# A change to a kernel

A Trainium2 kernel in raw Bass. Each change is traced through the code before it is run; then its result is given, and at the end why.

## The inputs

From the reference program:

~~~python
D_MODEL = 1024
BATCH = 1
SEQ = 256
DEPTH = 2
DEC_BATCH = 1
DEC_SEQ = 64
PAST_LEN = 256
CHUNK = 64
EPS = 1e-6
F32 = jnp.float32
D_RNN = 512
RNN_BLOCKS = 8
RNN_BLOCK = D_RNN // RNN_BLOCKS
CONV_W = 4
LRU_C = 8.0
D_POOL = 512
POOL_WINDOWS = (2, 4, 8, 16)
POOL_GROUPS = 4
POOL_GROUP = D_POOL // POOL_GROUPS
POOL_HIST = 15
N_HEADS = 8
HEAD_DIM = 64
ROT_DIM = HEAD_DIM // 4
ROPE_THETA = 500000.0
D_ATT = N_HEADS * 2 * HEAD_DIM
Q_BLOCK = 128
N_BRANCH = 3
IN_COLS = 2 * D_RNN + D_POOL + 3 * D_ATT + N_BRANCH * D_MODEL
PEER_HEADS = 8
D_KEY = 256
N_KEYS = 128
N_EXPERTS = N_KEYS * N_KEYS
PEER_TOPK = 16
PEER_BLOCK = 256
kernel_name = 'hybrid_rglru_pool_diffattn_peer_stream_step'
~~~

The reference program's inputs, by name, type and shape:

~~~text
x_prompt: float32 [1, 256, 1024]
x_sample: float32 [1, 64, 1024]
cache_k: float32 [2, 1, 256, 8, 2, 64]
cache_v: float32 [2, 1, 256, 8, 128]
state_conv: float32 [2, 1, 3, 512]
state_lru: float32 [2, 1, 512]
state_pool: float32 [2, 1, 15, 512]
norm1_g: float32 [2, 1024]
w_in: float32 [2, 1024, 7680]
conv_w: float32 [2, 4, 512]
conv_b: float32 [2, 512]
lru_wa: float32 [2, 8, 64, 64]
lru_ba: float32 [2, 512]
lru_wx: float32 [2, 8, 64, 64]
lru_bx: float32 [2, 512]
lru_L: float32 [2, 512]
pool_w: float32 [2, 4, 128, 128]
pool_scale: float32 [2, 512]
lam_q1: float32 [2, 64]
lam_k1: float32 [2, 64]
lam_q2: float32 [2, 64]
lam_k2: float32 [2, 64]
subln_g: float32 [2, 128]
proj_a: float32 [2, 512, 1024]
proj_b: float32 [2, 512, 1024]
proj_c: float32 [2, 1024, 1024]
w_out: float32 [2, 1024, 1024]
norm2_g: float32 [2, 1024]
peer_wq: float32 [2, 1024, 2048]
peer_subkeys: float32 [2, 2, 128, 128]
peer_u: float32 [2, 16384, 1024]
peer_v: float32 [2, 16384, 1024]
final_g: float32 [1024]
~~~

## The kernel

This version passes the check below. Parts that the changes do not touch are left out, as marked.

~~~python
from contextlib import ExitStack
import numpy as np
import concourse.bass as bass
from concourse import mybir
F32 = mybir.dt.float32
U32 = mybir.dt.uint32
ALU = mybir.AluOpType
ACT = mybir.ActivationFunctionType
AX_X = mybir.AxisListType.X
P = 128
DEPTH, D_MODEL, SEQ, DEC_SEQ, PAST = 2, 1024, 256, 64, 256
TOK = SEQ + DEC_SEQ
TILES = 3
TOKD = TILES * P
# ... lines 15 to 17 left out
CONV_W, POOL_HIST, CHUNK = 4, 15, 64
HEADS, HD = 8, 64
HW = 2 * HD
ROT = HD // 8
# ... lines 22 to 28 left out
FAR = -1e30
LOW = -3e38
SCALE = HD ** -0.5
CONV_HIST = CONV_W - 1
XA_S = CONV_HIST + SEQ
XA_W = XA_S + CONV_HIST + DEC_SEQ
XC_W = XA_W - CONV_HIST
XQ_S = POOL_HIST + SEQ
XQ_W = XQ_S + POOL_HIST + DEC_SEQ
# ... lines 38 to 88 left out
    def __init__(self, sem, per_layer, unit=1, start=0):
        self.sem, self.per_layer, self.unit, self.start = sem, per_layer, unit, start
    def at(self, l, n):
        return self.sem, (l * self.per_layer + n) * self.unit + self.start
def build(nc, x_prompt, x_sample, cache_k, cache_v, state_conv, state_lru, state_pool,
# ... lines 94 to 100 left out
    with ctx:
# ... lines 102 to 104 left out
        def signal(name, per_layer, unit=1, start=0):
            s = Signal(ctx.enter_context(nc.semaphore(name)), per_layer, unit, start)
            if start:
                started.append(s)
            return s
# ... lines 110 to 114 left out
            def cut(*shape, at=None):
                n = int(np.prod(shape))
                a = used[0] if at is None else at
                assert a + n <= size, (name, a, n)
                used[0] = a + n
                v = t[:, a:a + n]
                names = "abc"[:len(shape)]
                if len(shape) > 1:
                    v = v.rearrange(f"p ({' '.join(names)}) -> p {' '.join(names)}",
                                    **{names[i]: shape[i] for i in range(len(shape))})
                return v
            return cut
        X = sb("X", [P, TILES, D_MODEL])
        HT = sb("HT", [P, KC, TOKD])
        GC = sb("GC", [P, ROW_UV])
        G = GC[:, 0:D_MODEL]
        def two(a):
            return a.rearrange("p (k n) -> p k n", k=2)
        cut = parts("YT_SALL", 16 * TOK)
# ... lines 134 to 139 left out
        cut = parts("WQKV_E", 2 * KC * 3 * HW)
# ... lines 141 to 143 left out
        HN0 = cut(D_MODEL)
        STG = cut(2, NK)
        STG2 = cut(2, NK)
        CAND = cut(TOPK, TOPK)
        CAND2 = cut(TOPK, TOPK)
        UVX = cut(ROW_UV)
        cut = parts("MIX_RINGS", 8 * ROW_UV)
        MIX = cut(8, ROW_UV)
        HN = [HN0, MIX[:, 0, 0:D_MODEL], MIX[:, 0, D_MODEL:ROW_UV]]
        WF = [W[:, i].rearrange("p c n -> p (c n)") for i in range(SLOTS)]
        UV = [MIX[:, i, :] for i in range(1, 5)] + [UVX] + [MIX[:, i, :] for i in (5, 6, 7)] + [WF[i] for i in (2, 4, 3, 1)]
        OUTW = [two(x).rearrange("p k (c n) -> p k c n", c=KC) for x in (MIX[:, 1, :], MIX[:, 2, :], UVX, MIX[:, 0, :])]
        WQ012 = [MIX[:, i, :].rearrange("p (k c n) -> p k c n", k=2, c=KC) for i in (5, 6, 7)]
        XA = cut(RC, XA_W, at=0)
        XC = cut(RC, XC_W)
        RG = cut(RC, XC_W)
        IG = cut(RC, XC_W)
        DEC = cut(RC, XC_W)
        XQ = cut(RC, XQ_W)
        S1 = cut(RC, XQ_W)
        S2 = cut(RC, XQ_W)
        OALL = cut(TILES, HEADS, HW)
        ZH = cut(2, TILES * 3 * HW)
        ZH = [ZH[:, i, :].rearrange("p (t n) -> p t n", t=TILES) for i in range(2)]
        SUMS = [(S1, S2)[c % 2][:, c, :] for c in range(RC)]
        POOL_PARTS = ((POOL_HIST, SEQ, 0), (XQ_S + POOL_HIST, DEC_SEQ, SEQ))
        MT = cut(KC, 2 * P, at=0)
# ... lines 171 to 177 stand in the diff
        PTA = cut(3 * P)
        PTB = cut(3 * P)
        SQ = cut(TILES, HW)
        rows = cut(D_RNN, at=10672)
        SKR = cut(2, NK)
        LAMV = cut(4, HD)
        POOLW = cut(RC, P)
        PT = sb("PT", [P, RC, NROW])
        nsp = sb("nsp", [P, RC])
        spt = sb("spt", [P, 3, RC])
        SKT = sb("SKT", [P, 2, NK])
        BDA = sb("BDA", [P, RC, P])
        BDX = sb("BDX", [P, RC, P])
        SO = sb("SO", [P, RC, P])
        SOT = sb("SOT", [P, D_RNN])
        LD = sb("LD", [P, 2])
        LE = sb("LE", [P, 2])
        neg_lam = sb("neg_lam", [P, 1])
        LCON = sb("LCON", [P, 3])
        SUBG = sb("SUBG", [P, 1])
        QS = sb("QS", [P, 2, TOKD])
        ident = sb("ident", [P, P])
        twins = sb("twins", [P, P])
        eps_c = sb("eps_c", [P, 1])
        iota16 = sb("iota16", [P, TOPK])
        ROTT = sb("ROTT", [P, TILES, 2, ROT])
        PINV = sb("PINV", [P, 4, TOK])
# ... lines 205 to 211 left out
        CV = [CKV[:, i, 1] for i in range(2)]
        DG = GC[:, D_MODEL:D_MODEL + N_DG * CHUNK].rearrange("p (n c) -> p n c", n=N_DG)
        SG = sb("SG", [P, N_BRANCH, REST])
        HOT = sb("HOT", [P, 2, TOPK * TOPK])
        rot_a = sb("rot_a", [P, 4, TILES, 4, ROT])
        mxs = sb("mxs", [P, TILES, 2])
        nb = sb("nb", [P, TILES, 2])
        sme = sb("sme", [P, TILES, 2])
        rec = sb("rec", [P, TILES, 2])
        MX = sb("MX", [P, 2, TOPK])
        IX = sb("IX", [P, 2, TOPK], U32)
        IXF = sb("IXF", [P, 2, TOPK])
        BS = sb("BS", [P, TOPK])
        BC = sb("BC", [P, TOPK], U32)
        CI = sb("CI", [P, 2, TOPK], U32)
        CIF = sb("CIF", [P, 2, TOPK])
        I12 = sb("I12", [P, 2, TOPK])
        IDF = sb("IDF", [P, TOPK])
        IDX = sb("IDX", [P, 2, TOPK], U32)
        BSM = sb("BSM", [P, TOPK])
        GEX = sb("GEX", [P, 2, TOPK])
        GSM = sb("GSM", [P, 2])
        GRC = sb("GRC", [P, 1])
        GATE = sb("GATE", [P, TOPK])
        AV = sb("AV", [P, GROUP])
        GV = sb("GV", [P, GROUP])
        WV = sb("WV", [P, GROUP])
# ... lines 239 to 244 stand in the diff
        gain_in = landing("gain_in", 2)
        gain_used = signal("gain_used", 2)
        w_in_slot = [landing(f"w_in_slot{i}", SLOT_USES[i]) for i in range(SLOTS)]
        w_used = [signal(f"w_used{i}", SLOT_USES[i], start=1) for i in range(SLOTS)]
        qkv_in = [landing(f"qkv_in{i}", 3 * HEADS // 2) for i in range(2)]
        qkv_used = [signal(f"qkv_used{i}", HEADS // 2, start=1) for i in range(2)]
        cache_in = [landing(f"cache_in{i}", 2 * HEADS // 2) for i in range(2)]
        layer_done = signal("layer_done", 4, start=1)
        par_ps = signal("par_ps", 2)
        par_sb = signal("par_sb", 2)
        lam_dot = signal("lam_dot", 1)
        lam_exp = signal("lam_exp", 1)
        sp_in = signal("sp_in", 1)
        sp_ln = signal("sp_ln", 1)
        sp_out = signal("sp_out", 1)
        sq_done = signal("sq_done", 2 * TILES)
        hn_ready = signal("hn_ready", 2 * TILES)
        nt_ps = signal("nt_ps", 2 * TILES * TURNS)
        nt_ev = signal("nt_ev", 2 * TILES * TURNS)
        ff_ps = signal("ff_ps", 12)
        ff_ev = signal("ff_ev", 12)
        xc_ready = signal("xc_ready", 1)
        bd_ps = signal("bd_ps", 2 * RC)
        sig_ev = signal("sig_ev", 2 * RC)
        decay = signal("decay", 1)
        oma = signal("oma", 1)
        root = signal("root", 1)
        ya_ready = signal("ya_ready", 1)
        d_ready = signal("d_ready", 1)
        pl_ps = signal("pl_ps", RC)
        pl_ev = signal("pl_ev", RC)
        so_ready = signal("so_ready", 1)
        so_ps = signal("so_ps", 1)
        so_sb = signal("so_sb", 1)
        so_out = landing("so_out", 6)
        z_ps = signal("z_ps", TILES * HEADS)
        z_ev = signal("z_ev", TILES * HEADS)
        rot_mul = signal("rot_mul", 4 * HEADS)
        rot_done = signal("rot_done", 2 * HEADS, start=1)
# ... lines 284 to 290 stand in the diff
        nb_ready = signal("nb_ready", TILES * HEADS)
        ex_done = signal("ex_done", 2 * TILES * HEADS, start=1)
        p_ready = signal("p_ready", TILES * HEADS)
        pta_ps = signal("pta_ps", HEADS)
        ptb_ps = signal("ptb_ps", HEADS)
        pta_ev = signal("pta_ev", HEADS, start=1)
        ptb_ev = signal("ptb_ev", HEADS, start=1)
        att_done = signal("att_done", HEADS, start=1)
        cache_free = signal("cache_free", HEADS, start=2)
        o_ev = signal("o_ev", HEADS, start=1)
        sso_ready = signal("sso_ready", 1)
        sso_root = signal("sso_root", 1)
        on_ready = signal("on_ready", 1)
        yt_ps = signal("yt_ps", HEADS)
        yt_ev = signal("yt_ev", HEADS)
        ga_ps = signal("ga_ps", GB * N_BRANCH)
        sga_ev = signal("sga_ev", GB * N_BRANCH, start=N_BRANCH)
        pa_ps = signal("pa_ps", GB)
        m0_ev = signal("m0_ev", GB, start=1)
        outw_in = [landing(f"outw_in{i}", 1) for i in range(GB)]
        mta_ps = signal("mta_ps", GB)
        mta_ev = signal("mta_ev", GB)
        xa_ps = signal("xa_ps", GB)
        xa_ev = signal("xa_ev", GB)
        half_in = [landing(f"half_in{i}", KC - KEPT) for i in range(5)]
        half_used = [signal(f"half_used{i}", KC) for i in range(5)]
        cb_ps = signal("cb_ps", CHUNKS)
        sb_ev = signal("sb_ev", CHUNKS)
# ... lines 319 to 345 left out
        def small_loads(l):
            def row(name, n=1):
                return rows[ROW[name]:ROW[name] + n, :]
            def diag(t, half):
                a = half * HD
                return t[a:a + HD, :, a:a + HD]
            def blocks(w, half):
                return w[l].rearrange("(c two) i j -> two i c j", two=2)[half]
# ... lines 354 to 380 left out
        def _(sp):
            for t in range(2):
                sp.dma_start(X[:, t, :], x_prompt[0, t * P:(t + 1) * P, :]).then_inc(loaded_x.sem, 16)
            sp.dma_start(X[0:CHUNK, 2, :], x_sample[0]).then_inc(loaded_x.sem, 16)
            sp.dma_start(X[CHUNK:P, 2, :], x_sample[0]).then_inc(loaded_x.sem, 16)
            sp.dma_start(G, bcast(gains[0])).then_inc(gain_in.sem, 16)
            sp.wait_ge(setup.sem, 8)
            def unit(l, slot, n, srcs):
                sp.wait_ge(*w_used[slot].at(l, n))
                at = 0
                for k, src in enumerate(srcs):
                    c = src.shape[0] // P
                    i = sp.dma_start(W[:, slot, at:at + c, :], src.rearrange("(c p) n -> p c n", p=P))
                    at += c
                    i.then_inc(w_in_slot[slot].sem, 16)
            with sp.Fori(0, DEPTH) as l:
# ... lines 397 to 402 left out
                sp.nop(nofuse=True)
                loads = small_loads(l)
                assert len(loads) == NSMALL
                for dst, src in loads:
                    sp.dma_start(dst, src).then_inc(small_in.sem, 16)
# ... lines 408 to 410 left out
                sp.nop(nofuse=True)
# ... lines 412 to 427 left out
                sp.nop(nofuse=True)
                sp.dma_start(G, gains[bass.ds(l * 2 + 1, 1)].rearrange("a d -> (a d)").partition_broadcast(P))\
                    .then_inc(gain_in.sem, 16)
                def blocks(slot, n, src):
                    sp.wait_ge(*w_used[slot].at(l, n))
                    sp.nop(nofuse=True)
                    sp.dma_start(two(W[:, slot].rearrange("p c n -> p (c n)")), src.rearrange("k p m -> p k m"))\
                        .then_inc(w_in_slot[slot].sem, 16)
                def half(i, src):
                    return sp.dma_start(WH[i].rearrange("p c n -> p (c n)"), src)
# ... lines 438 to 441 left out
                sp.nop(nofuse=True)
                sp.wait_ge(*kv_stored.at(l, HEADS))
                sp.nop(nofuse=True)
# ... lines 445 to 450 left out
                def chunk_weights(c):
                    dc = c // 2
                    for i in CHUNK_W[c % 2]:
# ... lines 454 to 457 left out
                        sp.nop(nofuse=True)
                        half(i, merge_w[l, i, BLOCK_OF[dc]]).then_inc(half_in[i].sem, 16)
                def query_half(n):
# ... lines 461 to 464 left out
                    sp.nop(nofuse=True)
                    half(5, query_w[l, 2 * AHEAD + n]).then_inc(wqh_in.sem, 16)
                def rest_out(u):
                    if u < 2:
                        for i in range(2 * u, 2 * u + 2):
                            sp.wait_ge(*half_used[i].at(l, KC))
                            sp.nop(nofuse=True)
# ... lines 472 to 482 left out
                sp.nop(nofuse=True)
# ... lines 484 to 488 left out
            sp.dma_start(y_sample[0], HN[2][0:DEC_SEQ, :]).then_inc(stored.sem, 16)
            sp.wait_ge(stored.sem, 3 * 16)
        @block.gpsimd
        def _(pool):
# ... lines 493 to 507 left out
            for n, base in enumerate((0, CHUNK, -CHUNK)):
# ... lines 509 to 515 left out
            def rotary(l, h_before, par):
# ... lines 517 to 529 left out
                kcol, vcol = slice(HW, 2 * HW), slice(2 * HW, 3 * HW)
# ... lines 531 to 534 left out
                pool.dma_start(k_sample[l, 0, :, h].rearrange("p m d -> p (m d)"),
                               ZH[par][0:DEC_SEQ, 2, kcol]).then_inc(kv_out[par].sem, 16)
                pool.dma_start(v_sample[l, 0, :, h], ZH[par][0:DEC_SEQ, 2, vcol]).then_inc(kv_out[par].sem, 16)
# ... lines 538 to 540 left out
            def gathers(l, n):
                t, first = ORDER[n][0], GROUP * STEPS.index((n, 0))
                pool.wait_ge(*idx_ready.at(l, n + 1))
                for j in range(PICKS_T[t]):
                    p = first + j
                    r = SLOT_OF[p]
                    if NTH[p] == 0:
# ... lines 548 to 551 left out
                        if r == 10:
                            pool.wait_ge(*half_used[4].at(l, KC))
                            pool.nop(nofuse=True)
# ... lines 555 to 559 left out
                    pool.nop(nofuse=True)
                    pool.indirect_dma_start(UV[r], None, table, bass.IndirectOffsetOnAxis(IDX[:, n % 2, j:j + 1], 0))\
                        .then_inc(uv_in[r].sem, 16)
            with pool.Fori(0, DEPTH) as l:
# ... lines 564 to 574 left out
                pool.nop(nofuse=True)
                pool.drain().then_inc(layer_done.sem, 1)
                pool.wait_ge(*layer_done.at(l, 4))
        @block.tensor
        def _(pe):
# ... lines 580 to 592 left out
            def qkv(l, h, par, tiles):
                for t in tiles:
# ... lines 595 to 606 left out
                    if t == TILES - 1:
                        pe.drain().then_inc(qkv_used[par].sem, 1)
            def gate(l, u, b):
                pe.wait_ge(*sga_ev.at(l, u * N_BRANCH + (b + 1 - N_BRANCH)))
                pe.wait_ge(*w_in_slot[b].at(l, FF_USES[b] + u + 1))
                for c in range(KC):
                    i = pe.matmul(two(bank(b, 0, UNIT)), HT[:, c, 0:P], W2[b][:, :, c, :],
                                  start=c == 0, stop=c == KC - 1)
                i.then_inc(ga_ps.sem, 1)
                pe.drain().then_inc(w_used[b].sem, 1)
            def branches(l, u):
                pe.wait_ge(*m0_ev.at(l, u))
                pe.wait_ge(*w_in_slot[3].at(l, FF_USES[3] + u + 1))
                for b in range(2):
                    for c in range(RC):
                        pe.matmul(two(bank(3 + b, 0, UNIT)), YT[:, b * RC + c, 0:P], W2[3][:, :, b * RC + c, :],
                                  start=c == 0, stop=c == RC - 1)
                pe.drain().then_inc(w_used[3].sem, 1)
                pe.wait_ge(*w_in_slot[4].at(l, FF_USES[4] + u + 1))
                for c in range(HEADS):
                    i = pe.matmul(two(bank(5, 0, UNIT)), YT[:, 2 * RC + c, 0:P], W2[4][:, :, c, :],
                                  start=c == 0, stop=c == HEADS - 1)
                i.then_inc(pa_ps.sem, 1)
                pe.drain().then_inc(w_used[4].sem, 1)
# ... lines 631 to 638 left out
            def first_output(l, n, cs):
                for c in cs:
                    i = pe.matmul(two(bank(n, 0, UNIT)), MT0[:, c, :], OUTW[n][:, :, c, :],
# ... lines 642 to 644 left out
            def chunk(l, c, parts=(0, 1)):
# ... lines 646 to 662 left out
                if 1 in parts:
# ... lines 664 to 670 left out
                    pe.drain().then_inc(cb_ps.sem, 1)
            def rest_output(l, u):
# ... lines 673 to 676 left out
                for t in range(2):
                    for c in range(KC):
                        i = pe.matmul(two(bank(4 + u % 3, t * UNIT, (t + 1) * UNIT)), MT[:, c, t * P:(t + 1) * P],
                                      W2[u % 2][:, :, c, :], start=c == 0, stop=c == KC - 1)
                i.then_inc(xb_ps.sem, 1)
                pe.drain().then_inc(w_used[u % 2].sem, 1)
            def first_queries(l, h, k):
# ... lines 684 to 695 left out
                if h >= AHEAD:
                    pe.drain().then_inc(wqh_used.sem, 1)
# ... lines 698 to 702 left out
            def rest_queries(l, h):
# ... lines 704 to 706 left out
                for k in range(2):
                    for c in range(KC):
                        i = pe.matmul(bank(4 + 2 * slot, k * UNIT, (k + 1) * UNIT), W2[slot][:, k, c, :], HT[:, c, P:TOKD],
                                      start=c == 0, stop=c == KC - 1)
                i.then_inc(pq_ps.sem, 1)
                pe.drain().then_inc(w_used[slot].sem, 1)
            def rest_scores(l, h):
                pe.wait_ge(*pq_ev.at(l, PH + h + 1))
                for k in range(2):
                    for t in range(2):
                        i = pe.matmul(bank(5 + 2 * (h % 2), (2 * k + t) * P, (2 * k + t + 1) * P),
                                      QS[:, k, t * P:(t + 1) * P], SKT[:, k, :], start=True, stop=True)
                i.then_inc(sc_ps.sem, 1)
            def head(l, g, par, nxt):
                h = g * 2 + par
                z = ZH[par]
                pe.wait_ge(*rot_done.at(l, h * 2 + 2))
                pe.wait_ge(*ex_done.at(l, h * 2 * TILES))
                for t in range(TILES):
                    i = pe.transpose(bank(2, t * P, (t + 1) * P), z[:, t, 0:HW], ident[:, :])
                i.then_inc(qt_ps.sem, 1)
                pe.wait_ge(*pta_ev.at(l, h))
                for t in range(TILES):
                    pe.transpose(bank(3, t * P, (t + 1) * P), z[:, t, HW:2 * HW], ident[:, :])
                pe.wait_ge(cache_in[par].sem, (l * HEADS + (g * 2 + 2)) * 16)
                for t in range(2):
                    i = pe.transpose(bank(5, t * P, (t + 1) * P), CK[par][:, t, :], ident[:, :])
# ... lines 734 to 752 stand in the diff
                    gate(l, 0, 0)
                for t in range(2):
                    pe.wait_ge(*p_ready.at(l, h * TILES + t + 1))
                    for c in range(t + 1):
                        i = pe.transpose(bank(3, (t + c) * P, (t + c + 1) * P), PC[t][:, c * P:(c + 1) * P],
                                         ident[:, :])
                i.then_inc(pta_ps.sem, 1)
                pe.wait_ge(*p_ready.at(l, h * TILES + 3))
# ... lines 761 to 767 stand in the diff
                pe.matmul(bank(7, P, 2 * P), PTA[:, P:2 * P], v[0], start=True, stop=False)
                pe.matmul(bank(7, P, 2 * P), PTA[:, 2 * P:3 * P], v[1], start=False, stop=True)
                pe.wait_ge(*ptb_ev.at(l, h + 1))
                for c, vv in enumerate((CV[par][:, 0, :], CV[par][:, 1, :], v[2])):
                    i = pe.matmul(bank(7, 2 * P, 3 * P), PTB[:, c * P:(c + 1) * P], vv,
                                  start=c == 0, stop=c == 2)
                i.then_inc(att_done.sem, 1)
                pe.drain().then_inc(cache_free.sem, 1)
            def experts(l, s):
                t = ORDER[STEPS[s][0]][0]
                acc = ACC[t]
                for p in range(s * GROUP, (s + 1) * GROUP, 2):
                    pe.wait_ge(*dg_ready.at(l, p + 2))
                    pe.nop(nofuse=True)
                    pair = [(UV[SLOT_OF[p + i]][:, D_MODEL:ROW_UV], DG[:, (p + i) % N_DG, :]) for i in range(2)]
                    for a, b in ((pair[0], pair[1]),) if t < 2 else ((pair[0], pair[0]), (pair[1], pair[1])):
                        for d in range(2):
                            for swap, (v, w) in enumerate((a, b)):
                                for half in range(2):
                                    r = slice(half * CHUNK, (half + 1) * CHUNK)
                                    o = ((half + swap) % 2) * CHUNK
                                    n = (acc + 2 * half + d) * 512
                                    pe.matmul(ps[o:o + CHUNK, n:n + 512], w[r, :], v[r, d * 512:(d + 1) * 512],
                                              start=False, stop=False, skip_group_check=True)
                    pe.drain().then_inc(uv_free.sem, 2)
            norm_turn(0, 0, range(2))
            with pe.Fori(0, DEPTH) as l:
                norm_turn(l, 0, [2])
                pe.wait_ge(*nt_ev.at(l, TILES * TURNS))
                def ff(u):
# ... lines 798 to 806 left out
                    pe.drain().then_inc(w_used[FF_SLOT[u]].sem, 1)
# ... lines 808 to 843 left out
                pe.nop(nofuse=True)
# ... lines 845 to 859 left out
                pe.nop(nofuse=True)
# ... lines 861 to 867 left out
                pe.wait_ge(*mta_ev.at(l, GB - 1))
                for n in range(2):
                    pe.wait_ge(*outw_in[n].at(l, 1))
                    first_output(l, n, range(KC - 2))
                merged_turn(l, GB - 1)
                pe.wait_ge(*outw_in[2].at(l, 1))
                first_output(l, 2, range(KC - 2))
                pe.wait_ge(*mta_ev.at(l, GB))
                for n in range(3):
                    first_output(l, n, range(KC - 2, KC))
                pe.wait_ge(*outw_in[3].at(l, 1))
                first_output(l, 3, range(KC))
                chunk(l, 0, [0])
                norm_turn(l, 1, [0])
                pe.wait_ge(*nt_ev.at(l, (TILES + 1) * TURNS))
                for k in range(2):
                    first_queries(l, 0, k)
                first_scores(l, 0)
                for k in range(2):
                    first_queries(l, 1, k)
                chunk(l, 0, [1])
                first_scores(l, 1)
                chunk(l, 1)
                for k in range(2):
                    first_queries(l, 2, k)
                chunk(l, 2)
                first_scores(l, 2)
                for s in range(GROUPS):
# ... lines 896 to 904 stand in the diff
                            first_queries(l, h, s % 4)
                        if s % 4 == 2:
                            first_scores(l, h)
                    if 0 <= s - OUT_STEP < GB:
                        rest_output(l, s - OUT_STEP)
                    if s == TURN_STEP:
                        norm_turn(l, 1, [1, 2])
                    h, at = divmod(s - Q_STEP, 2)
                    if 0 <= h < PH:
                        if at == 0:
                            if h == 0:
                                pe.wait_ge(*nt_ev.at(l, 2 * TILES * TURNS))
                            rest_queries(l, h)
                        else:
                            rest_scores(l, h)
                    if s == GROUPS - 2:
                        pe.wait_ge(*x_done.at(l, 2))
                        norm_turn(l + 1, 0, [0])
                norm_turn(l + 1, 0, [1])
                pe.drain().then_inc(layer_done.sem, 1)
                pe.wait_ge(*layer_done.at(l, 4))
        @block.scalar
        def _(act):
            act.wait_ge(setup.sem, 13)
            act.wait_ge(loaded_x.sem, 4 * 16)
            def squares(tiles):
                for t in tiles:
                    act.activation(HN[t], X[:, t, :], ACT.Square, accum_out=ss[:, t:t + 1])
                    act.drain()
                    act.activation(sd[:, t:t + 1], ss[:, t:t + 1], ACT.Sqrt, bias=eps_c[:, :], scale=1.0 / D_MODEL)\
                        .then_inc(sq_done.sem, 1)
            def turned(l, n, tiles):
                for t in tiles:
                    for a in range(TURNS):
                        act.wait_ge(*nt_ps.at(l, (n * TILES + t) * TURNS + a + 1))
                        act.activation(HT[:, a * KC // TURNS:(a + 1) * KC // TURNS, t * P:(t + 1) * P],
                                       bank(TURN_BANK[n][t] + a).rearrange("p (c k) -> p c k", k=P), ACT.Copy)\
                            .then_inc(nt_ev.sem, 1)
            def z_out(l, g, par, tiles):
                h = g * 2 + par
                for t in tiles:
                    if t == 0 and not (isinstance(g, int) and g == 0):
                        act.wait_ge(*att_done.at(l, g * 2 + (par - 1)))
                        act.wait_ge(*kv_stored.at(l, g * 2 + (par - 1)))
                    act.wait_ge(*z_ps.at(l, h * TILES + t + 1))
                    act.activation(ZH[par][:, t, :], bank((par * TILES + t) % 2, 0, 3 * HW), ACT.Copy)\
                        .then_inc(z_ev.sem, 1)
# ... lines 952 to 968 stand in the diff
                    z_out(l, *nxt, [1, 2])
                act.wait_ge(*pta_ps.at(l, h + 1))
                act.activation(PTA, bank(3, 0, 3 * P), ACT.Copy).then_inc(pta_ev.sem, 1)
            def exponents(l, unit, half):
                act.wait_ge(*best_ready.at(l, unit + 1))
                act.activation(GEX[:, half, :], BSM[:, :], ACT.Exp, accum_out=GSM[:, half:half + 1])\
                    .then_inc(gex_ready.sem, 1)
            def weights(l, s):
                act.wait_ge(*av_ready.at(l, s + 1))
                act.activation(GV[:, :], AV[:, :], ACT.Gelu).then_inc(gv_ready.sem, 1)
                act.wait_ge(*wv_ready.at(l, s + 1))
                for j in range(GROUP):
                    p = s * GROUP + j
                    if p >= N_DG:
                        act.wait_ge(*uv_free.at(l, p + 1 - N_DG))
                    act.activation(DG[:, p % N_DG, :], twins[:, 0:CHUNK], ACT.Copy, scale=WV[:, j:j + 1])\
                        .then_inc(dg_ready.sem, 1)
            squares([0, 1])
            turned(0, 0, range(2))
            with act.Fori(0, DEPTH) as l:
                squares([2])
                turned(l, 0, [2])
                def ff(u):
                    kind, j = FF_UNITS[u]
                    for k in range(2):
                        n, c = 2 * u + k, 2 * j + k
                        act.wait_ge(*ff_ps.at(l, n + 1))
                        src = bank(4 + n % 2, 0, TOK)
                        if kind == 1:
                            act.activation(YT[:, c, :], src, ACT.Gelu)
                        else:
                            buf, h0, s0 = ((XA, CONV_HIST, XA_S + CONV_HIST), None,
                                           (XQ, POOL_HIST, XQ_S + POOL_HIST))[kind]
                            act.activation(buf[:, c, h0:h0 + SEQ], src[:, 0:SEQ], ACT.Copy)
                            act.activation(buf[:, c, s0:s0 + DEC_SEQ], src[:, SEQ:TOK], ACT.Copy)
                        act.drain().then_inc(ff_ev.sem, 1)
# ... lines 1005 to 1009 left out
                act.drain()
# ... lines 1011 to 1020 left out
                act.nop(nofuse=True)
                act.drain()
                for c in range(RC):
                    act.activation(DEC[:, c, :], RG[:, c, :], ACT.Exp, scale=nsp[:, c:c + 1])
                act.drain()
                for c in range(RC):
                    act.activation(RG[:, c, :], RG[:, c, :], ACT.Tanh, scale=nsp[:, c:c + 1])
                act.drain().then_inc(decay.sem, 1)
# ... lines 1029 to 1032 left out
                for c in range(RC):
                    act.wait_ge(*pl_ps.at(l, c + 1))
                    act.activation(YT[:, RC + c, :], bank(4 + c % 2, 0, TOK), ACT.Copy,
# ... lines 1036 to 1052 left out
                for hh in range(HEADS):
                    act.wait_ge(*yt_ps.at(l, hh + 1))
                    act.activation(YT[:, 2 * RC + hh, :], bank(6 + hh % 2, 0, TOK), ACT.Copy, scale=SUBG[:, 0:1])\
                        .then_inc(yt_ev.sem, 1)
                for u in range(GB):
# ... lines 1058 to 1060 left out
                    act.activation(MT0[:, 2 * u:2 * u + 2, :], two(bank(6 + u % 2, 0, UNIT)), ACT.Copy)\
                        .then_inc(mta_ev.sem, 1)
                def chunk(c):
# ... lines 1064 to 1066 left out
                    if c % 2 == 0:
                        act.activation(SG[:, 0:2, :], two(bank(4, 0, 2 * REST)), ACT.Sigmoid).then_inc(sb_ev.sem, 1)
                    else:
                        act.activation(SG[:, 2, :], bank(5, 0, REST), ACT.Sigmoid).then_inc(sb_ev.sem, 1)
                def first_queries(h):
                    act.wait_ge(*pq_ps.at(l, h + 1))
                    act.activation(QS[:, :, 0:P], two(bank(7, 0, 2 * P)), ACT.Copy).then_inc(pq_ev.sem, 1)
                def first_scores(h):
                    act.wait_ge(*sc_ps.at(l, h + 1))
                    act.activation(SALL0[:, 2 * h:2 * h + 2, :], two(bank(7, 2 * P, 4 * P)), ACT.Copy)\
                        .then_inc(sc_ev.sem, 1)
                def rest_queries(h):
                    act.wait_ge(*pq_ps.at(l, PH + h + 1))
                    act.activation(QS[:, :, 0:UNIT], two(bank(4 + 2 * (h % 2))), ACT.Copy).then_inc(pq_ev.sem, 1)
                def rest_scores(h):
                    act.wait_ge(*sc_ps.at(l, PH + h + 1))
                    act.activation(SALL12[:, :, 2 * h:2 * h + 2, :].rearrange("p t a k -> p a t k"),
                                   bank(5 + 2 * (h % 2)).rearrange("p (a t k) -> p a t k", a=2, t=2),
                                   ACT.Copy).then_inc(sc_ev.sem, 1)
                def shift(t):
                    act.wait_ge(*uv_free.at(l, DONE_T[t]))
                    for half in range(2):
                        r, o = slice((1 - half) * CHUNK, (2 - half) * CHUNK), slice(half * CHUNK, (half + 1) * CHUNK)
                        n = (ACC[t] + 2 * half) * 512
                        i = act.activation(SHIFT[o, :], ps[r, n:n + D_MODEL], ACT.Copy)
# ... lines 1092 to 1137 left out
                        act.wait_ge(*x_done.at(l, 2))
                        squares([1])
                    if s == GROUPS - 1:
                        turned(l + 1, 0, range(2))
                act.drain().then_inc(layer_done.sem, 1)
                act.wait_ge(*layer_done.at(l, 4))
            squares([2])
        @block.vector
        def _(dve):
            dve.wait_ge(setup.sem, 13)
            dve.wait_ge(loaded_x.sem, 4 * 16)
            def fence():
                dve.drain()
            def normed(l, n, t):
                dve.wait_ge(*sq_done.at(l, n * TILES + t + 1))
                dve.reciprocal(rstd[:, t:t + 1], sd[:, t:t + 1])
                fence()
                dve.wait_ge(*gain_in.at(l, n + 1))
                dve.scalar_tensor_tensor(out=HN[t], in0=X[:, t, :], scalar=rstd[:, t:t + 1],
                                         in1=G, op0=ALU.mult, op1=ALU.mult).then_inc(hn_ready.sem, 1)
            def head(l, g, par):
                h = g * 2 + par
                dve.wait_ge(*kt_ps.at(l, h + 1))
                dve.tensor_copy(KT[:, 0:SEQ], bank(3, 0, SEQ))
                dve.tensor_copy(KT[:, 2 * SEQ:2 * SEQ + P], bank(3, SEQ, SEQ + P))
                dve.tensor_copy(KT[:, SEQ:2 * SEQ], bank(5, 0, PAST))
                dve.drain().then_inc(kt_ev.sem, 1)
                for t in range(TILES):
# ... lines 1166 to 1175 stand in the diff
                                              AX_X, ALU.max)
                    fence()
                    dve.tensor_scalar(nb[:, t, :], mxs[:, t, :], -SCALE, None, ALU.mult)\
                        .then_inc(nb_ready.sem, 1)
                for t in range(TILES):
                    n = P * (t + 1) if t < 2 else PAST + DEC_SEQ
                    dve.wait_ge(*ex_done.at(l, h * 2 * TILES + 2 * t + 2))
                    dve.reciprocal(rec[:, t, :], sme[:, t, :])
                    fence()
                    dve.tensor_tensor(rec[:, t, 1:2], rec[:, t, 1:2], neg_lam[:, :], ALU.mult)
                    dve.tensor_scalar(PC[t][:, 0:n], PR[t][:, 0, :], rec[:, t, 0:1], None, ALU.mult)
                    fence()
                    dve.scalar_tensor_tensor(out=PC[t][:, 0:n], in0=PR[t][:, 1, :], scalar=rec[:, t, 1:2],
                                             in1=PC[t][:, 0:n], op0=ALU.mult, op1=ALU.add)
                    dve.drain().then_inc(p_ready.sem, 1)
                dve.wait_ge(*ptb_ps.at(l, h + 1))
                dve.tensor_copy(PTB[:, :], bank(4, 0, 3 * P)).then_inc(ptb_ev.sem, 1)
                dve.wait_ge(*att_done.at(l, h + 1))
                dve.tensor_copy(OALL[:, :, h, :], bank(7, 0, 3 * P).rearrange("p (t e) -> p t e", t=TILES))\
                    .then_inc(o_ev.sem, 1)
                fence()
                o = OALL[:, :, bass.ds(h, 1), :].rearrange("p t a e -> p t (a e)")
                dve.tensor_tensor(SQ, o, o, ALU.mult)
                fence()
                dve.tensor_reduce(sso[:, :, bass.ds(h, 1)].rearrange("p t a -> p (t a)"), SQ, AX_X, ALU.add)
            def lists(t, h):
                return SALL0[:, 2 * h:2 * h + 2, :] if t == 0 else SALL12[:, t - 1, 2 * h:2 * h + 2, :]
            def best_keys(t, h):
# ... lines 1204 to 1238 left out
            def indices(t, half):
# ... lines 1240 to 1253 left out
                for a in range(2):
                    dve.tensor_reduce(I12[:, a, :], hot[a], AX_X, ALU.add)
# ... lines 1256 to 1261 left out
                else:
                    for i in range(2):
                        r = slice(i * CHUNK, (i + 1) * CHUNK)
                        dve.tensor_scalar(IDX[r, half, 0:8], IDF[r, i * 8:(i + 1) * 8], LCON[r, 2:3], None, ALU.add)
                dve.drain().then_inc(idx_ready.sem, 1)
# ... lines 1267 to 1272 left out
            def dots(l, t, s):
# ... lines 1274 to 1278 left out
                dve.drain().then_inc(av_ready.sem, 1)
            def weigh(l, t, g, s):
# ... lines 1281 to 1284 left out
                else:
                    for i in range(2):
                        r = slice(i * CHUNK, (i + 1) * CHUNK)
                        dve.tensor_tensor(WV[r, :], GV[r, :], GATE[r, i * 8 + a:i * 8 + a + GROUP], ALU.mult)
                dve.drain().then_inc(wv_ready.sem, 1)
# ... lines 1290 to 1301 left out
            def chunk(l, c):
                dc = BLOCK_OF[c // 2]
                dve.wait_ge(*sb_ev.at(l, c + 1))
                dve.nop(nofuse=True)
                if c % 2 == 0:
                    dve.tensor_tensor(SG[:, 0:2, :], SG[:, 0:2, :], two(bank(6, 0, 2 * REST)), ALU.mult)
# ... lines 1308 to 1317 left out
            def rest_output(l, u):
                dve.wait_ge(*xb_ps.at(l, u + 1))
                x = X[:, 1:3, u * UNIT:(u + 1) * UNIT]
                dve.tensor_tensor(x, x, two(bank(4 + u % 3)), ALU.add).then_inc(xb_ev.sem, 1)
            def clear(t):
                dve.memset(ps[:, ACC[t] * 512:(ACC[t] + 4) * 512], 0.0).then_inc(acc_clear.sem, 1)
            def add_experts(l, t):
                dve.wait_ge(*uv_free.at(l, DONE_T[t]))
                sums = [ps[:, n * 512:n * 512 + D_MODEL] for n in (ACC[t], ACC[t] + 2)]
                if t < 2:
                    for half in range(2):
                        r = slice(half * CHUNK, (half + 1) * CHUNK)
# ... lines 1330 to 1339 left out
            with dve.Fori(0, DEPTH) as l:
                normed(l, 0, 2)
                dve.drain().then_inc(gain_used.sem, 1)
# ... lines 1343 to 1347 left out
                dve.drain().then_inc(lam_dot.sem, 1)
# ... lines 1349 to 1360 left out
                dve.drain().then_inc(sp_in.sem, 1)
# ... lines 1362 to 1370 left out
                dve.nop(nofuse=True)
# ... lines 1372 to 1378 left out
                dve.nop(nofuse=True)
# ... lines 1380 to 1390 left out
                dve.drain().then_inc(xc_ready.sem, 1)
                dve.tensor_copy(SO[:, :, ST_CP:ST_CP + CONV_HIST], XA[:, :, SEQ:SEQ + CONV_HIST])
# ... lines 1393 to 1410 left out
                dve.drain().then_inc(d_ready.sem, 1)
                dve.wait_ge(*decay.at(l, 1))
                dve.tensor_scalar(XA[:, :, 0:XC_W], RG[:, :, :], -1.0, 1.0, ALU.mult, ALU.add)
                fence()
                dve.reciprocal(XA[:, :, 0:XC_W], XA[:, :, 0:XC_W])
                fence()
                dve.scalar_tensor_tensor(out=RG[:, :, :], in0=RG[:, :, :], scalar=-2.0, in1=XA[:, :, 0:XC_W],
                                         op0=ALU.mult, op1=ALU.mult)
                dve.drain().then_inc(oma.sem, 1)
                dve.tensor_tensor(IG[:, :, :], IG[:, :, :], XC[:, :, :], ALU.mult)
                dve.wait_ge(*root.at(l, 1))
                dve.nop(nofuse=True)
                fence()
                dve.tensor_tensor(IG[:, :, :], IG[:, :, :], RG[:, :, :], ALU.mult)
                fence()
                s0 = SEQ + CONV_HIST
                for c in range(RC):
                    dve.tensor_tensor_scan(RG[:, c, 0:SEQ], DEC[:, c, 0:SEQ], IG[:, c, 0:SEQ], 0.0,
                                           ALU.mult, ALU.add)
                    dve.tensor_tensor_scan(RG[:, c, s0:XC_W], DEC[:, c, s0:XC_W], IG[:, c, s0:XC_W],
                                           PT[:, c, ROW["lru_state"]:ROW["lru_state"] + 1],
                                           ALU.mult, ALU.add)
                fence()
                dve.wait_ge(*ff_ev.at(l, 12))
                dve.tensor_tensor(YT[:, 0:RC, 0:SEQ], YT[:, 0:RC, 0:SEQ], RG[:, :, 0:SEQ], ALU.mult)
                dve.tensor_tensor(YT[:, 0:RC, SEQ:TOK], YT[:, 0:RC, SEQ:TOK], RG[:, :, s0:XC_W], ALU.mult)
                dve.tensor_copy(SO[:, :, ST_PP:ST_PP + POOL_HIST], XQ[:, :, SEQ:SEQ + POOL_HIST])
                dve.tensor_copy(SO[:, :, ST_PS:ST_PS + POOL_HIST], XQ[:, :, XQ_W - POOL_HIST:XQ_W])
                dve.tensor_copy(SO[:, :, ST_LP:ST_LP + 1], RG[:, :, SEQ - 1:SEQ])
                dve.tensor_copy(SO[:, :, ST_LS:ST_LS + 1], RG[:, :, XC_W - 1:XC_W])
                dve.drain().then_inc(so_ready.sem, 1)
# ... lines 1442 to 1449 stand in the diff
                fence()
                dve.drain().then_inc(sso_ready.sem, 1)
                dve.wait_ge(*sso_root.at(l, 1))
                dve.reciprocal(sso[:, :, :], rso[:, :, :])
                fence()
                for t in range(TILES):
                    dve.tensor_tensor(OALL[:, t], OALL[:, t],
                                      sso[:, t, :].unsqueeze(2).to_broadcast([P, HEADS, HW]), ALU.mult)
                dve.drain().then_inc(on_ready.sem, 1)
                for u in range(GB):
                    dve.wait_ge(*sga_ev.at(l, (u + 1) * N_BRANCH))
                    dve.wait_ge(*pa_ps.at(l, u + 1))
                    dve.nop(nofuse=True)
                    sg = [SGA[:, u % 2, b, :] for b in range(N_BRANCH)]
                    for b in range(N_BRANCH):
                        dve.tensor_tensor(sg[b], sg[b], bank(3 + b, 0, UNIT), ALU.mult)
                    fence()
                    dve.tensor_tensor(sg[0], sg[0], sg[1], ALU.add)
                    fence()
                    dve.tensor_tensor(M0[:, u * UNIT:(u + 1) * UNIT], sg[0], sg[2], ALU.add).then_inc(m0_ev.sem, 1)
                for n in range(GB):
                    dve.wait_ge(*xa_ps.at(l, n + 1))
                    x = X[:, 0, n * UNIT:(n + 1) * UNIT]
                    dve.tensor_tensor(x, x, bank(n, 0, UNIT), ALU.add).then_inc(xa_ev.sem, 1)
                fence()
                normed(l, 1, 0)
                route(l, 0, range(4))
                dve.wait_ge(*nt_ev.at(l, (TILES + 1) * TURNS))
                dve.nop(nofuse=True)
# ... lines 1479 to 1481 left out
                for s in range(GROUPS):
# ... lines 1483 to 1491 left out
                    if s == TURN_STEP:
                        normed(l, 1, 1)
                        normed(l, 1, 2)
                        dve.drain().then_inc(gain_used.sem, 1)
# ... lines 1496 to 1499 left out
                    if s == BEGIN_T[1]:
                        add_experts(l, 0)
                        dve.drain().then_inc(x_done.sem, 1)
                        clear(1)
                    if s == BEGIN_T[2] - 1:
                        dve.wait_ge(*sc_ev.at(l, Q_BLOCKS))
                        dve.nop(nofuse=True)
                        clear(2)
                    if s * GROUP == DONE_T[1] + GROUP:
                        add_experts(l, 1)
                        dve.drain().then_inc(x_done.sem, 1)
# ... lines 1511 to 1516 left out
                dve.drain().then_inc(layer_done.sem, 1)
                dve.wait_ge(*layer_done.at(l, 4))
            normed(DEPTH, 0, 2)
            dve.drain().then_inc(y_ready.sem, 1)
# ... lines 1521 to 1527 left out
def constants():
    pos = np.concatenate([np.arange(SEQ), PAST + np.arange(DEC_SEQ), PAST + np.arange(DEC_SEQ)])
# ... lines 1530 to 1532 left out
    t = np.concatenate([np.arange(SEQ), PAST + np.arange(DEC_SEQ)])
# ... lines 1534 to 1565 left out
~~~

## The check

Each version is built for the chip and then run in the instruction-level simulator with its race detector on. The run must end, and the outputs must be finite and agree with the reference within bounds. A version can fail by a data race, a semaphore race, a deadlock, NaN or inf, wrong values, a read of memory that it has not written, or a refusal by the build. The simulator fills memory that was never written with NaN and refuses most reads of bytes that still belong to an earlier tile.

## Change 1, to the kernel above

~~~diff
--- before.py
+++ after.py
@@ -171,7 +171,7 @@
         SGA = cut(2, N_BRANCH, UNIT, at=3 * ROW_UV)
         M0 = cut(D_MODEL, at=4 * ROW_UV)
         MT0 = cut(KC, P)
-        QT = cut(2, TOKD, at=0)
+        QT = cut(TOKD, at=0)
         KT = cut(2 * PAST + P)
         PR = [cut(2, P), cut(2, 2 * P), cut(2, PAST + DEC_SEQ)]
         PC = [cut(P), cut(2 * P), cut(3 * P)]
@@ -239,6 +239,8 @@
         ps = ctx.enter_context(nc.psum_tensor("ps", [P, 8 * 512], F32))
         def bank(i, a=0, b=512):
             return ps[:, i * 512 + a:i * 512 + b]
+        def scores(t, m):
+            return bank(((3, 7), (4, 6), (5, 2))[t][m], 0, (P, 2 * P, PAST + DEC_SEQ)[t])
         setup = signal("setup", 0)
         loaded_x = landing("loaded_x", 0)
         loaded_t = landing("loaded_t", 0)
@@ -284,7 +286,7 @@
         kv_out = [landing(f"kv_out{i}", 4 * HEADS // 2) for i in range(2)]
         kv_stored = signal("kv_stored", HEADS, start=1)
         qt_ps = signal("qt_ps", HEADS)
-        qt_ev = signal("qt_ev", 2 * HEADS)
+        qt_ev = signal("qt_ev", HEADS)
         kt_ps = signal("kt_ps", HEADS)
         kt_ev = signal("kt_ev", HEADS)
         s_ps = signal("s_ps", TILES * HEADS)
@@ -734,19 +736,22 @@
                 i.then_inc(kt_ps.sem, 1)
                 if nxt:
                     qkv(l, nxt, 1 - par, [0])
-                pe.wait_ge(*qt_ev.at(l, h * 2 + 2))
+                pe.wait_ge(*qt_ev.at(l, h + 1))
                 pe.wait_ge(*kt_ev.at(l, h + 1))
                 pe.wait_ge(*ptb_ev.at(l, h))
+                d = [slice(m * HD, (m + 1) * HD) for m in range(2)]
+                pe.wait_ge(*o_ev.at(l, h))
+                pe.nop(nofuse=True)
                 for t in range(2):
                     n = (t + 1) * P
                     for m in range(2):
-                        out = bank(4 if t == 0 else 6, m * n, (m + 1) * n)
-                        i = pe.matmul(out, QT[:, m, t * P:(t + 1) * P], KT[:, 0:n], start=True, stop=True)
-                    i.then_inc(s_ps.sem, 1)
+                        pe.matmul(scores(t, m), QT[d[m], t * P:(t + 1) * P], KT[d[m], 0:n],
+                                  start=True, stop=True)
+                    pe.drain().then_inc(s_ps.sem, 1)
                 for m in range(2):
-                    i = pe.matmul(bank(5 if m == 0 else 2, 0, PAST + DEC_SEQ), QT[:, m, 2 * P:3 * P],
-                                  KT[:, SEQ:SEQ + PAST + DEC_SEQ], start=True, stop=True)
-                i.then_inc(s_ps.sem, 1)
+                    pe.matmul(scores(2, m), QT[d[m], 2 * P:3 * P],
+                              KT[d[m], SEQ:SEQ + PAST + DEC_SEQ], start=True, stop=True)
+                pe.drain().then_inc(s_ps.sem, 1)
                 if nxt:
                     qkv(l, nxt, 1 - par, [1, 2])
                 else:
@@ -761,7 +766,6 @@
                 for c in range(3):
                     i = pe.transpose(bank(4, c * P, (c + 1) * P), PC[2][:, c * P:(c + 1) * P], ident[:, :])
                 i.then_inc(ptb_ps.sem, 1)
-                pe.wait_ge(*o_ev.at(l, h))
                 pe.wait_ge(*pta_ev.at(l, h + 1))
                 v = [z[:, t, 2 * HW:3 * HW] for t in range(TILES)]
                 pe.matmul(bank(7, 0, P), PTA[:, 0:P], v[0], start=True, stop=True)
@@ -896,9 +900,9 @@
                     for t in range(TILES):
                         if s == BEGIN_T[t]:
                             pe.wait_ge(*acc_clear.at(l, t + 1))
-                    experts(l, s)
                     if s + AHEAD < CHUNKS:
                         chunk(l, s + AHEAD)
+                    experts(l, s)
                     h = AHEAD + s // 4
                     if h < PH:
                         if s % 4 < 2:
@@ -952,17 +956,14 @@
             def head(l, g, par, nxt):
                 h = g * 2 + par
                 act.wait_ge(*qt_ps.at(l, h + 1))
-                for m in range(2):
-                    d = slice(m * HD, (m + 1) * HD)
-                    act.activation(QT[d, m, :], bank(2, 0, TOKD)[d], ACT.Copy).then_inc(qt_ev.sem, 1)
+                act.activation(QT, bank(2, 0, TOKD), ACT.Copy).then_inc(qt_ev.sem, 1)
                 if nxt is not None:
                     z_out(l, *nxt, [0])
                 for t in range(TILES):
                     act.wait_ge(*nb_ready.at(l, h * TILES + t + 1))
                     n = P * (t + 1) if t < 2 else PAST + DEC_SEQ
                     for m in range(2):
-                        src = (bank(4, m * n, (m + 1) * n), bank(6, m * n, (m + 1) * n),
-                               bank(5 if m == 0 else 2, 0, n))[t]
+                        src = scores(t, m)
                         act.activation(PR[t][:, m, :], src, ACT.Exp, bias=nb[:, t, m:m + 1], scale=SCALE,
                                        accum_out=sme[:, t, m:m + 1]).then_inc(ex_done.sem, 1)
                 if nxt is not None:
@@ -1166,10 +1167,11 @@
                     dve.wait_ge(*s_ps.at(l, h * TILES + t + 1))
                     if t < 2:
                         n = P * (t + 1)
-                        maps = bank(4 if t == 0 else 6, 0, 2 * n).rearrange("p (m k) -> p m k", m=2)
-                        dve.memset(maps[0:CHUNK, :, n - CHUNK:n], FAR)
+                        for m in range(2):
+                            dve.memset(scores(t, m)[0:CHUNK, n - CHUNK:n], FAR)
                         fence()
-                        dve.tensor_reduce(mxs[:, t, :], maps, AX_X, ALU.max)
+                        for m in range(2):
+                            dve.tensor_reduce(mxs[:, t, m:m + 1], scores(t, m), AX_X, ALU.max)
                     else:
                         for m in range(2):
                             dve.tensor_reduce(mxs[:, t, m:m + 1], bank(5 if m == 0 else 2, 0, PAST + DEC_SEQ),
@@ -1442,8 +1444,6 @@
                 dve.wait_ge(*so_ps.at(l, 1))
                 dve.tensor_copy(SOT[:, :], bank(6)).then_inc(so_sb.sem, 1)
                 dve.memset(PC[2][:, PAST + DEC_SEQ:3 * P], 0.0)
-                dve.memset(QT[HD:P, 0, :], 0.0)
-                dve.memset(QT[0:HD, 1, :], 0.0)
                 with dve.Fori(0, HEADS // 2) as g:
                     for par in range(2):
                         head(l, g, par)
~~~

### Trace

1. The diff in order.
   - `QT` shrinks from `cut(2, TOKD, at=0)` to `cut(TOKD, at=0)`, so every later cut up to `SQ` moves down 384 columns.
   - `scores(t, m)` is new: banks 3/7, 4/6, 5/2, with widths 128, 256, 320.
   - `qt_ev` goes from 2 to 1 per head.
   - PE `head`: the wait is `h + 1`, the `o_ev` wait moves ahead of the scores, a nop is added, K becomes 64 rows on partitions 0-63 and 64-127, and `s_ps` sits on a drain.
   - The old `o_ev` wait is removed.
   - `chunk(l, s + AHEAD)` now precedes `experts(l, s)`.
   - ACT: one copy of bank 2 into `QT`; the exponents read `scores`.
   - DVE: masks and maxima are taken per map; the two `QT` memsets are gone.

2. Space. `QT` is 0-384 and `KT` (640) is 384-1024. `PR` (256+512+640) is 1024-2432 and `PC` (128+256+384) is 2432-3200. `PTA` is 3200-3584, `PTB` 3584-3968, `SQ` 3968-4352. The old end was 4736, so nothing grows. The cuts with `at=` (`rows` at 10672) stay put.

3. Do the moved cuts meet live data of the first half of the layer? `XA` is 0-1304, `XC` 1304-2596, `RG` 2596-3888, `IG` 3888-5180.
   - The last reads of these on DVE are the scans, the `YT` products and the `SO` copies, drained by `so_ready` before the head loop.
   - `KT`, `PC`, `PTB` and `SQ` are written by DVE after that.
   - ACT writes `PR` and `PTA` after `nb_ready` and `pta_ps`, which follow DVE's head work.
   - ACT writes `QT` over `XA` columns 0-384, whose last DVE read is before `oma`. The old ACT write covered these columns too, but only on partitions 0-63. The ACT wait on `oma` is not printed, but PE's rotated inputs and ACT's `root` stage belong to the same chain.
   The `PC[2]` pad is now 3136-3200, inside `RG`. It is set by DVE after its own reads of `RG`, and no other cut covers it.

4. After attention, `OUTW[0]` lies over 2048-4096 and `OUTW[1]` over 4096-6144. `SQ` used to lie wholly in the second; columns 3968-4096 now lie in the first. Could the load into `MIX[:, 1, :]` be released by a wait that covers PE's reads of `PTB` but not DVE's `SQ` reduction? The issuing lines are left out. This stays a residual risk, not a finding.

5. `QT` contents. The old code zeroed the half of each map that did not belong to it. Now rows 0-63 of `QT` meet rows 0-63 of `KT`, and likewise 64-127, so the sum over 64 rows equals the old sum over 128 with zeros. ACT writes all 128 rows and 384 columns from bank 2, all of which the three transposes wrote. No zero is needed, so the removed memsets leave no unwritten read.

6. Operand legality. Both operands start at partition 0 or at 64, and the output is 128 partitions. The Trainium skill's TensorE page allows row tiles whose row position follows the operands' start. Widths 128, 256 and 320 fp32 fit one bank each. DVE and ACT may read and write fp32 PSUM. `QT[d[m], ...]` is two-dimensional, as `cut` with one shape returns.

7. Two row tiles may run together. The Trainium skill's PSUM page warns that writes from different row tiles into one bank collide. Here t=0 uses banks 3 and 7, then a drain; t=1 uses 4 and 6, then a drain; t=2 uses 5 and 2, then a drain. The partner is always in another bank, and the drain keeps successive pairs apart. The neighbouring `qkv` writes banks 0/1.

8. Bank 3. The K transposes go there. DVE copies both pieces before `kt_ev`, and PE waits `kt_ev.at(l, h + 1)` before `scores(0, 0)`. Later `PC` transposes return to bank 3 after `p_ready.at(l, h*3+1)`, which follows `ex_done` for t=0, hence both the DVE and the ACT reads. The next head's K transposes wait `pta_ev.at(l, h + 1 - 1)` in its own numbering, which covers the `PTA` copy.

9. Bank 7. Head 0 of layer 0 waits `o_ev` for 0+0+1 = 1, the start value. Head 3 waits for 4, head 7 for 8, and layer 1 head 0 for 9, after all eight increments. So `scores(0, 1)` comes after the `OALL` copy of the previous head. Head 0 might meet an older reader of bank 7 from the first half of the layer. `kt_ev` comes from DVE inside its head and `qt_ev` from ACT inside its head, both in-order queues past their earlier PSUM work. The attention matmul into bank 7 waits `pta_ev(h+1)`, behind `p_ready` for t=0 and 1, so ACT's read of bank 7 has ended. The removed wait is thus replaced by the earlier one.

10. Banks 4, 6, 5, 2. Bank 4 takes t=1 after `ptb_ev.at(l, h)`; `PTB` transposes return after `p_ready` 3. Bank 6 in head 0 held the state turn, and DVE's `SOT` copy precedes `kt_ev`; in later heads `ex_done.at(l, h*6)` at the head's start covers it. Bank 5 is guarded by `kt_ev`, bank 2 by `qt_ev`. DVE's t=2 branch still names banks 5 and 2, columns 0-320, the same as `scores(2, m)`.

11. Counts. `qt_ev` gets one increment per head: head 0 waits 1, head 7 waits 8, layer 1 head 0 waits 9. `s_ps` gets three per head, and DVE waits h*3+t+1. Can the moved `o_ev` wait close a cycle? DVE passes `o_ev` of head h-1 before `kt_ev` of head h, which PE already waits for, so no new edge arises.

12. Reuse of `QT` and `KT`. ACT rewrites `QT` after the next `qt_ps`, and PE issues that transpose after the drains behind the previous scores. DVE rewrites `KT` after `kt_ps`, likewise.

13. Mask. For n=128 columns 64-128, for n=256 columns 192-256, rows 0-63, in each map: the old region. `fence()` separates the memset from the reductions, and another precedes `nb`.

14. Swapped `chunk` and `experts`. Could `chunk(l, s + AHEAD)` need something that only `experts(l, s)` releases? Its waits at 646-662 are left out. Printed consumers of its banks are ACT's sigmoids into `SG` and DVE's `chunk`. ACT's `weights` waits `uv_free` at p + 1 - N_DG, an older ring turn. DVE's `add_experts` at `BEGIN_T[1]` needs only earlier steps, and PE waits `acc_clear` before either call. The gather for r == 10 waits `half_used[4]`, which an earlier chunk can only bring forward. Both pieces end in drains, so row-tiled expert matmuls do not overlap the chunk's. Chunk starts touch banks 4-6 by the printed readers, while expert accumulators for the tile then current must be elsewhere, as interleaving already required.

15. Weighing. No printed line yields a fault. The riskiest new access is `scores(0, 1)` into bank 7 ahead of attention output, closed by the moved `pe.wait_ge(*o_ev.at(l, h))`. The rest of the doubt is in the unprinted `OUTW` load waits and chunk waits. The forecast is a pass.

Verdict before the run: it passes the check (chance of passing: 83 in 100).

### Result

The version passed the check. It also gave the right result on a Trainium2 chip.

## Why change 1 passed

A near version failed with a data race:

~~~text
PsumBankConflict: PSUM bank conflict (core 0): Activation READ(ps) and the earlier DVE WRITE(ps) both use PSUM bank 4, partitions 0-31, and nothing orders them: the earlier instruction is DVE instruction #90 and engine Activation is only synchronized with DVE instructions through #89.
Prior Instruction I-10399 : DVE Memset wait:S[s_ps]>=R[DVE_tmp_10396] out=[dt.float32@ps_set+2368:[[4096, 64], [1024, 2], [1, 64]]] mode=Const constant=4048155338 
[cut]
~~~

From that version to this one (the hunks that bear on the fault; one other is left out):

~~~diff
--- before.py
+++ after.py
@@ -240,4 +240,6 @@
         def bank(i, a=0, b=512):
             return ps[:, i * 512 + a:i * 512 + b]
+        def scores(t, m):
+            return bank(((3, 7), (4, 6), (5, 2))[t][m], 0, (P, 2 * P, PAST + DEC_SEQ)[t])
         setup = signal("setup", 0)
         loaded_x = landing("loaded_x", 0)
@@ -739,13 +741,14 @@
                 pe.wait_ge(*ptb_ev.at(l, h))
                 d = [slice(m * HD, (m + 1) * HD) for m in range(2)]
+                pe.wait_ge(*o_ev.at(l, h))
                 pe.nop(nofuse=True)
                 for t in range(2):
                     n = (t + 1) * P
                     for m in range(2):
-                        pe.matmul(bank(4 + 2 * m, t * P, t * P + n), QT[d[m], t * P:(t + 1) * P], KT[d[m], 0:n],
+                        pe.matmul(scores(t, m), QT[d[m], t * P:(t + 1) * P], KT[d[m], 0:n],
                                   start=True, stop=True)
-                pe.drain().then_inc(s_ps.sem, 2)
+                    pe.drain().then_inc(s_ps.sem, 1)
                 for m in range(2):
-                    pe.matmul(bank(5 if m == 0 else 2, 0, PAST + DEC_SEQ), QT[d[m], 2 * P:3 * P],
+                    pe.matmul(scores(2, m), QT[d[m], 2 * P:3 * P],
                               KT[d[m], SEQ:SEQ + PAST + DEC_SEQ], start=True, stop=True)
                 pe.drain().then_inc(s_ps.sem, 1)
@@ -962,5 +964,5 @@
                     n = P * (t + 1) if t < 2 else PAST + DEC_SEQ
                     for m in range(2):
-                        src = bank(4 + 2 * m, t * P, t * P + n) if t < 2 else bank(5 if m == 0 else 2, 0, n)
+                        src = scores(t, m)
                         act.activation(PR[t][:, m, :], src, ACT.Exp, bias=nb[:, t, m:m + 1], scale=SCALE,
                                        accum_out=sme[:, t, m:m + 1]).then_inc(ex_done.sem, 1)
@@ -1166,8 +1168,9 @@
                     if t < 2:
                         n = P * (t + 1)
-                        maps = two(ps[:, 4 * 512:8 * 512])[:, :, t * P:t * P + n]
-                        dve.memset(maps[0:CHUNK, :, n - CHUNK:n], FAR)
+                        for m in range(2):
+                            dve.memset(scores(t, m)[0:CHUNK, n - CHUNK:n], FAR)
                         fence()
-                        dve.tensor_reduce(mxs[:, t, :], maps, AX_X, ALU.max)
+                        for m in range(2):
+                            dve.tensor_reduce(mxs[:, t, m:m + 1], scores(t, m), AX_X, ALU.max)
                     else:
                         for m in range(2):
~~~

The weak place is the overlap inside one head. DVE signals `nb_ready` for t=0 and goes straight on to mask t=1, while ACT, released by that same signal, reads the t=0 scores. No wait orders that DVE write after that ACT read, so only separate banks keep them apart.

The table in `scores` provides this: t=0 uses banks 3 and 7, t=1 banks 4 and 6, t=2 banks 5 and 2.

The near version used `bank(4 + 2 * m, t * P, t * P + n)`, which puts t=0 and t=1 of one map in the same bank. Its message fits the t=1 mask. Offset 2368 is 2048 + 320, bank 4 column 320 = 128 + 256 - 64, and the step of 1024 reaches bank 6. The ACT read is likely the t=0 exponent of map 0, columns 0-128. The columns are disjoint, yet the Trainium skill's PSUM page says ScalarE and VectorE on one bank and quadrant collide whatever the columns. That page and the message decide the case.

The kernel before the change had t=0 in bank 4 and t=1 in bank 6. Taking bank 7 for t=0 adds a reader to clear, DVE's `OALL` copy. The wait `pe.wait_ge(*o_ev.at(l, h))`, now ahead of the scores, orders that. The `kt_ev` wait above it already does too: DVE copies `OALL` for one head before it drains into `kt_ev` for the next. Dropping the `o_ev` wait was not run.

The trace in hindsight. The forecast was right. Steps 9 and 10 carried most of it, with the o_ev counts 1, 4, 8 and 9 correct on recount. Step 7 listed the deciding banks, but only against PE row tiles; no step tested DVE's t=1 `memset` against ACT's t=0 read, the pair that broke the near version.

Step 3 is false at "no other cut covers it": `MIX = cut(8, ROW_UV)` spans columns 3136-3200, and `MIX[:, 1, :]` is `OUTW[0]`.

Step 4 (the `OUTW` load) and step 14 (chunk waits) rested on left-out lines, and step 14's accumulators that "must be elsewhere" was a guess. The simulator pass found no race in either; the chip's right result shows no harm in that run.

To carry over. When score maps are moved between PSUM banks, check each DVE write of the next tile against the ACT read of the previous tile by bank and quadrant, not by column. Where a tile gains a bank, also check that its last reader is waited for before the new write.
